# A change to a kernel

A Trainium2 kernel in raw Bass. Each change is traced through the code before it is run; then its result is given, and at the end why.

## The inputs

From the reference program:

~~~python
D_MODEL = 1024
BATCH = 1
SEQ = 256
DEPTH = 2
DEC_BATCH = 1
DEC_SEQ = 512
PAST_LEN = 128
GRID_W = 64
HEAD_DIM = 64
BRANCH_WIDTH = 256
N_BRANCHES = 4
NA_HEADS = 4
NA_KH_MAX = 8
NA_KW = 16
NA_QBLK_W = 16
NA_KBLK_W = NA_QBLK_W + NA_KW
ML_HEADS = 4
ML_CHUNK = 64
ML_N_GATES = 4
CONV_WIDTH = 31
ATT_Q_HEADS = 4
ATT_KV_HEADS = 2
ATT_GROUP = ATT_Q_HEADS // ATT_KV_HEADS
ATT_QBLK = 128
ROPE_THETA = 10000.0
ROPE_AXIS_DIM = HEAD_DIM // 2
MOE_GROUPS = 4
MOE_EXPERTS_PER_GROUP = 4
MOE_N_EXPERTS = MOE_GROUPS * MOE_EXPERTS_PER_GROUP
MOE_TOP_K = 2
MOE_D_EXPERT = 256
NORM_EPS = 1e-6
NEG_INF = -1e30
F32 = jnp.float32
NA_COLS = 3 * NA_HEADS * HEAD_DIM
ML_COLS = 4 * ML_HEADS * HEAD_DIM + ML_N_GATES * ML_HEADS
CONV_COLS = 2 * BRANCH_WIDTH
ATT_COLS = (ATT_Q_HEADS + 2 * ATT_KV_HEADS) * HEAD_DIM
IN_COLS = NA_COLS + ML_COLS + CONV_COLS + ATT_COLS
kernel_name = 'hybrid_bidir_encoder_na_mlstm_conv_gqa_hmoe'
~~~

The reference program's inputs, by name, type and shape:

~~~text
x_prompt: float32 [1, 256, 1024]
x_sample: float32 [1, 512, 1024]
norm_mix_g: float32 [2, 1024]
w_in: float32 [2, 1024, 2832]
na_rpb: float32 [2, 4, 15, 31]
ml_gate_b: float32 [2, 4, 4]
ml_norm_g: float32 [2, 256]
conv_dw_w: float32 [2, 31, 256]
conv_dw_b: float32 [2, 256]
conv_norm_g: float32 [2, 256]
conv_norm_b: float32 [2, 256]
att_q_norm_g: float32 [2, 64]
att_k_norm_g: float32 [2, 64]
w_branch: float32 [2, 4, 256, 1024]
w_gate: float32 [2, 1024, 4096]
b_gate: float32 [2, 4096]
w_out: float32 [2, 1024, 1024]
norm_ffn_g: float32 [2, 1024]
moe_w_group: float32 [2, 1024, 4]
moe_b_group: float32 [2, 4]
moe_w_expert: float32 [2, 1024, 4, 4]
moe_b_expert: float32 [2, 4, 4]
moe_w1: float32 [2, 16, 1024, 256]
moe_w3: float32 [2, 16, 1024, 256]
moe_w2: float32 [2, 16, 256, 1024]
final_norm_g: float32 [1024]
~~~

## The kernel

This version passes the check below. Parts that the changes do not touch are left out, as marked.

~~~python
from contextlib import ExitStack
import numpy as np
import concourse.bass as bass
from concourse import mybir
F32 = mybir.dt.float32
ALU = mybir.AluOpType
ACT = mybir.ActivationFunctionType
AX = mybir.AxisListType
P = 128
D = 1024
KD = D // P
L = 2
GROUPS = [(0, 2), (2, 4)]
T = sum(n for _, n in GROUPS)
TOK = T * P
HALF = TOK // 2
GRID = 64
HD = 64
BW = 256
HEADS = 4
TAPS = 31
PAD = TAPS // 2
NBR = 4
# ... lines 24 to 29 stand in the diff
MIX_CHUNKS = 14
CW = KD * 512
EW = KD * 2 * DE + 2 * D
SEGS = [(0, 256, 0), (256, 512, 256 + PAD)]
CONV_OUT = TOK + PAD
CONV_IN = TOK + 3 * PAD
ATT_UNITS = T * HEADS
PP_GMIX, PP_GFFN, PP_CW, PP_CB, PP_GB, PP_BG = 0, 8, 16, 78, 80, 81
# ... lines 38 to 45 stand in the diff
    def __call__(self, ins, sem=None):
        sem = self.chain if sem is None else sem
        ins.then_inc(sem, 1)
        self.n[sem.num] = self.n.get(sem.num, 0) + 1
        self.eng.wait_ge(sem, self.n[sem.num])
# ... lines 51 to 53 left out
CHUNK_NAMES = ["cv", "at", "gate0", "gate1", "gate2", "ml", "mo", "na", "nv", "gate3", "gate4", "gate5", "gate6",
# ... lines 55 to 58 left out
def schedule():
    steps, count, at = [], {}, {}
    def add(kind, *key):
        i = count.get(kind, 0)
        count[kind] = i + 1
# ... lines 64 to 112 left out
            gate()
            add("ml", g, h)
    add("mnorm")
# ... lines 116 to 122 stand in the diff
        units_of[kind] = i + 1
    last_proj = {}
    for kind, i, key in steps:
        if kind == "proj":
            last_proj[chunk_of(*key)] = i
    tt, ts_, stt = nc.vector.tensor_tensor, nc.vector.tensor_scalar, nc.vector.scalar_tensor_tensor
    reduce_, scan, activate = nc.vector.tensor_reduce, nc.vector.tensor_tensor_scan, nc.scalar.activation
    ctx = ExitStack()
    with ctx:
        def sb(name, shape):
            return ctx.enter_context(nc.sbuf_tensor(name, shape, F32))
        def once(name):
            return ctx.enter_context(nc.semaphore(name))
        layer_sems = []
        def sem(name):
            s = ctx.enter_context(nc.semaphore(name))
            layer_sems.append(s.num)
            return s
        x = sb("x", [P, T, D])
        hT = sb("hT", [P, KD, TOK])
        ring = sb("ring", [P, 2, CW])
        wide = sb("wide", [P, CW])
        reg_a = sb("reg_a", [P, 4608])
# ... lines 146 to 148 left out
        consts = sb("consts", [P, C_N])
        rows = sb("rows", [P, R_N])
        pp = sb("pp", [P, PP_N])
        prob = sb("prob", [P, 2, 512])
        probT = sb("probT", [P, 2, 512])
        outb = sb("outb", [P, 2, BW])
        am_rows = sb("am_rows", [P, TOK])
        dg = sb("dg", [P, 512])
        ones = sb("ones", [P, 4])
# ... lines 158 to 169 stand in the diff
        naqk = reg_a[:, 0:4 * TOK].rearrange("p (j t) -> p j t", j=4)
        nav = reg_a[:, 3072:4608].rearrange("p (t c) -> p t c", t=T)
        hm = reg_a[:, 0:1536].rearrange("p (t c) -> p t c", t=T)
# ... lines 173 to 177 left out
        mT = reg_b[:, 0:KD * TOK].rearrange("p (k t) -> p k t", k=KD)
        rope_tmp = oT[:, 0:3, :].rearrange("p a (b c) -> p (a b) c", c=384)
        cvt = oT[:, 0:2, :].rearrange("p a (b c) -> p (a b) c", c=BW)
# ... lines 181 to 187 stand in the diff
        am = small[:, 200:248].rearrange("p (t d h) -> p t d h", t=T, d=2)
        em = small[:, 248:296].rearrange("p (t d h) -> p t d h", t=T, d=2)
        den = small[:, 296:304].rearrange("p (d t) -> p d t", d=2)
        den2 = small[:, 304:312].rearrange("p (d t) -> p d t", d=2)
# ... lines 192 to 199 stand in the diff
        expert_in = [sem("expert_in0"), sem("expert_in1")]
        proj_mm, turn_mm, score_mm, pt_mm, pv_mm = (sem("proj_mm"), sem("turn_mm"), sem("score_mm"), sem("pt_mm"),
                                                    sem("pv_mm"))
        decay_mm, mlpv_mm = sem("decay_mm"), sem("mlpv_mm")
        a_mix, proj_ev, turn_ev, exp_done, pt_ev = (sem("a_mix"), sem("proj_ev"), sem("turn_ev"), sem("exp_done"),
                                                    sem("pt_ev"))
        gate_out = [sem("gate_out0"), sem("gate_out1")]
        ctanh_done, lsig_ln, decay_done = sem("ctanh_done"), sem("lsig_ln"), sem("decay_done")
        v_mix, glu_done, rope_done, conv_done, cz_done, cn_done = (
            sem("v_mix"), sem("glu_done"), sem("rope_done"), sem("conv_done"), sem("cz_done"), sem("cn_done"))
        max_done, head_done, score_free, bias_done = sem("max_done"), sem("head_done"), sem("score_free"), sem("bias_done")
        lsig_min, rows_done, masked, mlh_done, mn_done = (sem("lsig_min"), sem("rows_done"), sem("masked"),
                                                          sem("mlh_done"), sem("mn_done"))
        mix_var, mix_rs = sem("mix_var"), sem("mix_rs")
# ... lines 214 to 224 stand in the diff
                sp.dma_start(consts[:, :], consts_in).then_inc(inputs_in, 16)
                sp.dma_start(x[:, 0:2, :], x_prompt.rearrange("b (t p) d -> p (b t) d", p=P)).then_inc(inputs_in, 16)
                sp.dma_start(x[:, 2:6, :], x_sample.rearrange("b (t p) d -> p (b t) d", p=P)).then_inc(inputs_in, 16)
# ... lines 228 to 233 stand in the diff
                pool.wait_ge(setup_done, 3)
# ... lines 235 to 241 stand in the diff
                @block.sync
                def _(sp):
                    read_params(sp)
                    if turned is None:
                        for t in range(T):
                            sp.wait_ge(h_done, t + 1)
                            y, r = (y_prompt, t) if t < 2 else (y_sample, t - 2)
                            sp.dma_start(y[0, r * P:(r + 1) * P, :], hb[:, t % 2, :]).then_inc(stored[t % 2], 16)
                        for s in range(2):
                            sp.wait_ge(stored[s], 16 * (T // 2))
                @block.scalar
                def _(act):
                    done = Tally(act, a_chain)
                    for t in range(T):
                        done(activate(squares, x[:, t, :], ACT.Square, accum_out=msq[:, t:t + 1]),
                             sq_done if t == T - 1 else a_chain)
                @block.gpsimd
                def _(pool):
                    pool.wait_ge(var_done, 1)
                    nc.gpsimd.tensor_tensor(rstd[:, 0:T], msq[:, 8:8 + T], nhalf[:, 0:T], ALU.pow).then_inc(rs_done, 1)
                @block.vector
                def _(dve):
# ... lines 264 to 277 stand in the diff
                    scale(0)
                    for t in range(T):
                        if t + 1 < T:
# ... lines 281 to 286 stand in the diff
                               ALU.mult).then_inc(ht_ev, 1)
                if turned is None:
                    return
                @block.tensor
                def _(pe):
                    for t in range(T):
                        pe.wait_ge(h_done, t + 1)
                        for q in range(2):
                            if t >= 2:
# ... lines 296 to 302 stand in the diff
                         ).then_inc(chunk_in[c % 2], 16)
        def wait_chunk(pe, c):
            pe.wait_ge(chunk_in[c % 2], 16 * (c // 2 + 1))
# ... lines 306 to 311 left out
        def mix_tensor(pe):
            def proj(i, name, u):
# ... lines 314 to 318 left out
                for k in range(KD):
                    st = dict(start=(k == 0), stop=(k == KD - 1))
                    if name in ("cv", "na", "ml", "mg", "gate"):
                        j, hf = (u // 2 % 4, u % 2) if name != "mg" else (2, u)
                        mm = nc.tensor.matmul(bank[i % 2][:, 0:HALF], w[:, k, j * P:(j + 1) * P],
                                              hT[:, k, hf * HALF:(hf + 1) * HALF], **st)
                    else:
                        n = BW if name == "mo" else 512
                        mm = nc.tensor.matmul(bank[i % 2][:, 0:n], hT[:, k, u * P:(u + 1) * P], w[:, k, 0:n], **st)
# ... lines 328 to 425 left out
        def mix_scalar(act):
# ... lines 427 to 463 left out
            def exp(i, name, tile, h):
                S = GROUPS[tile_group(tile)][1] * P
# ... lines 466 to 472 left out
            def ptrans(i, name, tile, h):
                S = GROUPS[tile_group(tile)][1] * P
# ... lines 475 to 501 left out
            def decay(i, g, h, d):
                first, n = GROUPS[g]
                S = n * P
# ... lines 505 to 527 left out
        def mix_vector(dve):
# ... lines 529 to 563 left out
            def score(i, name, tile, h):
                S = GROUPS[tile_group(tile)][1] * P
# ... lines 566 to 581 left out
                if h == 0 and (name, tile) not in (("at", 0), ("at", 1)):
                    prev = (name, tile - 2) if tile >= 2 else ("at", tile + 4)
# ... lines 584 to 626 left out
            def decay(i, g, h, d):
                n = GROUPS[g][1]
                S = n * P
# ... lines 630 to 635 left out
            def ml(i, g, h):
                nonlocal s_next
                first, n = GROUPS[g]
                S = n * P
# ... lines 640 to 681 left out
                def _(sp):
                    for c in range(MIX_CHUNKS):
                        if c >= 2:
                            sp.wait_ge(proj_mm, last_proj[c - 2] + 1)
                        load_chunk(sp, layer, c)
                        if c == 1:
                            sp.dma_start(wide[:, :], bias_in[bass.ds(layer, 1)].rearrange("a p n -> (a p) n")
                                         ).then_inc(bias_in_sem, 16)
                @block.gpsimd
                def _(pool):
                    for r, n in enumerate([36, T, 24]):
                        pool.wait_ge(mix_var, r + 1)
                        nc.gpsimd.tensor_tensor(rstd[:, 0:n], msq[:, 0:n], nhalf[:, 0:n], ALU.pow).then_inc(mix_rs, 1)
# ... lines 695 to 697 left out
        def merge(layer):
# ... lines 699 to 702 left out
            with nc.Block() as block:
                @block.sync
                def _(sp):
                    for c in range(2):
                        sp.dma_start((wide[:, :], reg_a[:, 0:CW])[c], wb[bass.ds(layer * 2 + c, 1)]
                                     .rearrange("a p n -> (a p) n")).then_inc(wb_in[c], 16)
                    for s in range(2):
                        sp.wait_ge(gate_out[s], 16 * GATE_UNITS // 4)
                    for m in range(KD):
                        if m >= 2:
                            sp.wait_ge(gated, 8 * (m - 1))
                        sp.dma_start(ring[:, m % 2, 0:NBR * TOK].rearrange("p (n t) -> p n t", n=NBR),
                                     gate_dram[NBR * m:NBR * (m + 1)].rearrange("n p t -> p n t")
                                     ).then_inc(gates_back[m % 2], 16)
                    sp.dma_start(wr_sb[:, :, :].rearrange("p k n -> p (k n)"),
                                 wr[bass.ds(layer, 1)].rearrange("a p n -> (a p) n")).then_inc(wr_in, 16)
                    for c in range(MIX_CHUNKS, CHUNKS):
                        sp.wait_ge(gated, 8 * (KD - 1 + c - MIX_CHUNKS))
                        load_chunk(sp, layer, c)
                @block.tensor
                def _(pe):
                    for q, (m, n, hf) in enumerate(units):
# ... lines 725 to 727 left out
                        for k in range(2):
                            mm = nc.tensor.matmul(bank[q % 8][:, 0:HALF],
# ... lines 730 to 733 left out
                    for o in range(2 * T):
# ... lines 735 to 739 left out
                        for k in range(KD):
                            mm = nc.tensor.matmul(bank[o % 4][:, :], mT[:, k, t * P:(t + 1) * P], w[:, k, :],
                                                  start=(k == 0), stop=(k == KD - 1))
                        mm.then_inc(out_mm, 1)
# ... lines 744 to 749 stand in the diff
                        gate = ring[:, m % 2, n * TOK + hf * HALF:n * TOK + (hf + 1) * HALF]
                        to, tmp = mT[:, m, half[hf]], dg[:, 0:HALF]
                        done(stt(tmp if n else to, gate, 1.0, bank[q % 8][:, 0:HALF], ALU.add, ALU.mult), gated)
                        if n:
                            done(tt(to, to, tmp, ALU.add), merged if n == NBR - 1 else None)
                    for o in range(2 * T):
                        c, t = o // T, o % T
                        dve.wait_ge(out_mm, o + 1)
# ... lines 758 to 787 stand in the diff
                    pe.wait_ge(wr_in, 16)
                    for t in range(T):
                        for k in range(KD):
# ... lines 791 to 857 stand in the diff
                    done(reduce_(ein, prod.rearrange("p t g j -> p t j g"), AX.X, ALU.add))
                    done(reduce_(top1, ein, AX.X, ALU.max))
                    first_of(ein, top1, first1)
# ... lines 861 to 894 stand in the diff
                sp.dma_start(rows[:, :], rows_in[bass.ds(layer, 1), :].to_broadcast([P, R_N])).then_inc(params_in, 16)
# ... lines 896 to 901 stand in the diff
            return read
        with nc.Fori(0, L) as layer:
            normalised("norm1", read_layer_params(layer), PP_GMIX, sem)
            mix(layer)
            merge(layer)
            normalised("norm2", read_first_experts(layer), PP_GFFN, sem)
            experts(layer)
            first, last = min(layer_sems), max(layer_sems)
            assert last - first + 1 == len(layer_sems)
# ... lines 911 to 914 left out
def constants():
    c = np.zeros((P, C_N), np.float32)
    c[:, C_ID:C_ID + P] = np.eye(P)
    p = np.arange(P)
    inv = np.float32(10000.0) ** (-np.arange(0, HD // 2, 2, dtype=np.float32) / np.float32(HD // 2))
    for tile in range(T):
        tok = (tile - GROUPS[tile_group(tile)][0]) * P + p
        pos = np.stack([tok // GRID, tok % GRID], -1).astype(np.float32)
        ang = (pos[:, :, None] * inv.astype(np.float32)).astype(np.float32)
        cos, sin = np.cos(ang), np.sin(ang)
        c[:, C_COS + HD * tile:C_COS + HD * (tile + 1)] = np.concatenate([cos, cos], -1).reshape(P, HD)
        c[:, C_SIN + HD * tile:C_SIN + HD * (tile + 1)] = np.concatenate([-sin, sin], -1).reshape(P, HD)
    q, k = (p % GRID)[:, None], np.arange(GRID)[None]
    start = np.clip(q - 8, 0, GRID - 16)
    c[:, C_WIN:C_WIN + GRID] = np.where((k >= start) & (k < start + 16), 0.0, NEG)
# ... lines 930 to 936 stand in the diff
    w = a["w_in"]
    na, ml, gt, cv, at = 0, 768, 768 + 1024, 768 + 1040, 768 + 1040 + 512
    last = np.zeros((L, D, 512), w.dtype)
# ... lines 940 to 951 left out
    wd = np.stack([kp(chunks[name]) for name in CHUNK_NAMES], 1).reshape(L * CHUNKS, P, CW)
    wb = a["w_branch"].reshape(L, NBR, 2, P, 2, 512).transpose(0, 4, 3, 1, 2, 5).reshape(L * 2, P, CW)
    w13 = np.concatenate([a["moe_w1"], a["moe_w3"]], 3).reshape(L * NE, D, 2 * DE)
    w2 = a["moe_w2"].reshape(L * NE, 2, P, D).transpose(0, 2, 1, 3).reshape(L * NE, P, 2 * D)
    we = np.concatenate([kp(w13), w2], 2)
    wr = kp(np.concatenate([a["moe_w_group"], a["moe_w_expert"].reshape(L, D, NE)], 2))
    turned = lambda v, n: v.reshape(L, n, P).transpose(0, 2, 1)
# ... lines 959 to 968 left out
    side = np.arange(2)[:, None]
    r = np.clip(np.arange(16)[None] - side, 0, 14)
# ... lines 971 to 977 stand in the diff
    nc = bacc.Bacc("TRN2", target_bir_lowering=False, num_devices=1)
    arrays, args = {}, []
    for name, a in laid_out({k: np.asarray(v) for k, v in inputs.items()}).items():
        a = np.ascontiguousarray(a)
# ... lines 982 to 987 stand in the diff
    program(nc, *args)
    r = run_bass_kernel_spmd(nc, [arrays], core_ids=[0])
    return tuple(r.results[0][name] for name in outs)
~~~

## The check

Each version is built for the chip and then run in the instruction-level simulator with its race detector on. The run must end, and the outputs must be finite and agree with the reference within bounds. A version can fail by a data race, a semaphore race, a deadlock, NaN or inf, wrong values, a read of memory that it has not written, or a refusal by the build. The simulator fills memory that was never written with NaN and refuses most reads of bytes that still belong to an earlier tile.

## Change 1, to the kernel above

~~~diff
--- before.py
+++ after.py
@@ -24,6 +24,10 @@
 NG = 4
 NE = 16
 DE = 256
+TOP = 2
+SPARE = 12
+assert TOP * TOK // (P + 1) <= SPARE
+BLOCKS = NE + SPARE
 EPS = 1e-6
 NEG = -1e30
 CHUNKS = 16
@@ -38,8 +42,8 @@
 PP_N = 113
 R_ATT, R_ML, R_CG, R_CB, R_MOE = 0, 384, 640, 896, 1152
 R_N = 1172
-C_ID, C_COS, C_SIN, C_WIN, C_TRI, C_IOTA = 0, 128, 512, 896, 960, 1216
-C_N = 1220
+C_ID, C_COS, C_SIN, C_WIN, C_TRI, C_IOTA, C_E128, C_BEFORE = 0, 128, 512, 896, 960, 1216, 1228, 1244
+C_N = 1372
 class Tally:
     def __init__(self, eng, chain):
         self.eng, self.chain, self.n = eng, chain, {}
@@ -116,7 +120,7 @@
     turns("ml")
     assert next(gates_left, None) is None
     return steps, at
-def program(nc, x_prompt, x_sample, wd, wb, we, wr, pp_in, rows_in, fin_in, bias_in, consts_in, gate_dram, y_prompt, y_sample):
+def program(nc, x_prompt, x_sample, wd, wb, we, wr, pp_in, rows_in, fin_in, bias_in, ffn_in, consts_in, gate_dram, blocks, y_prompt, y_sample):
     steps, at = schedule()
     units_of = {}
     for kind, i, key in steps:
@@ -158,12 +162,16 @@
         gbuf = sb("gbuf", [P, 2, TOK])
         wr_sb = sb("wr_sb", [P, KD, NG + NE])
         small = sb("small", [P, 1024])
+        slots = ctx.enter_context(nc.sbuf_tensor("slots", [P, T * TOP], mybir.dt.uint32))
+        table = ctx.enter_context(nc.sbuf_tensor("table", [P, SPARE + 1], mybir.dt.int32))
         ident = consts[:, C_ID:C_ID + P]
         cos = consts[:, C_COS:C_COS + 384].rearrange("p (t d) -> p t d", t=T)
         sin = consts[:, C_SIN:C_SIN + 384].rearrange("p (t d) -> p t d", t=T)
         win = consts[:, C_WIN:C_WIN + GRID]
         tri = consts[:, C_TRI:C_TRI + 256].rearrange("p (d t) -> p d t", d=2)
-        iota4 = consts[:, C_IOTA:C_IOTA + 4]
+        iota = consts[:, C_IOTA:C_IOTA + SPARE]
+        e128 = consts[:, C_E128:C_E128 + NE]
+        before = consts[:, C_BEFORE:C_BEFORE + P]
         cvag = reg_a[:, 0:4 * TOK].rearrange("p (j t) -> p j t", j=4)
         cvy = reg_a[:, 0:2 * CONV_OUT].rearrange("p (j t) -> p j t", j=2)
         cvz = reg_a[:, 3072:4608].rearrange("p (t c) -> p t c", t=T)
@@ -181,7 +189,7 @@
         top_rows, sum_rows = oT[:, 2, :], oT[:, 3, :]
         bias_tab = wide[:, :].rearrange("p (h r c) -> p h r c", h=HEADS, r=16)
         mlw = wide[:, :].rearrange("p (d j t) -> p d j t", d=2, j=4)
-        tanh_buf = [prob[:, 0, 0:HALF], prob[:, 1, 0:HALF], probT[:, 0, 0:HALF], probT[:, 1, 0:HALF]]
+        h_rows = ring[:, :, :].rearrange("p a b -> p (a b)")[:, 0:T * D].rearrange("p (t d) -> p t d", t=T)
         slot_w = [oT[:, :, :].rearrange("p a b -> p (a b)")[:, 0:EW], reg_b[:, 0:EW]]
         msq, rstd, nhalf = small[:, 0:64], small[:, 64:128], small[:, 128:192]
         negm, rsum, rrec = small[:, 192:194], small[:, 194:196], small[:, 196:197]
@@ -192,8 +200,8 @@
         lmean = small[:, 312:318]
         bg_half = small[:, 320:352]
         rt = small[:, 352:1024]
-        comb = small[:, 928:1024].rearrange("p (t e) -> p t e", t=T)
         bank = [ctx.enter_context(nc.psum_tensor(f"bank{i}", [P, 512], F32)) for i in range(8)]
+        rows_init = once("rows_init")
         inputs_in, setup_done, stored = once("inputs_in"), once("setup_done"), [once("stored0"), once("stored1")]
         chunk_in = [sem("chunk_in0"), sem("chunk_in1")]
         params_in, bias_in_sem, wb_in, wr_in = sem("params_in"), sem("bias_in"), [sem("wb_in0"), sem("wb_in1")], sem("wr_in")
@@ -214,11 +222,16 @@
         v_merge, bgh_done, branch_mm = sem("v_merge"), sem("bgh_done"), sem("branch_mm")
         gates_back = [sem("gates_back0"), sem("gates_back1")]
         gated, merged, out_mm, out_ev = sem("gated"), sem("merged"), sem("out_mm"), sem("out_ev")
-        v_route, route_mm, route_diff, route_exp, comb_done = (
-            sem("v_route"), sem("route_mm"), sem("route_diff"), sem("route_exp"), sem("comb_done"))
-        v_exp, up_mm, th_done, hid_done, hid_mm, hid_ev = (sem("v_exp"), sem("up_mm"), sem("th_done"), sem("hid_done"),
-                                                           sem("hid_mm"), sem("hid_ev"))
-        down_mm, y_ev = sem("down_mm"), sem("y_ev")
+        v_route, route_mm, route_diff, route_exp, assigned = (
+            sem("v_route"), sem("route_mm"), sem("route_diff"), sem("route_exp"), sem("assigned"))
+        rank_mm, slots_done, table_done, ffn_row_in = sem("rank_mm"), sem("slots_done"), sem("table_done"), sem("ffn_row")
+        scattered, block_in = sem("scattered"), [sem("block_in0"), sem("block_in1")]
+        xt_mm, xt_ev, up_mm, th_done = sem("xt_mm"), sem("xt_ev"), sem("up_mm"), sem("th_done")
+        v_exp, hid_done, hid_mm, hid_ev = sem("v_exp"), sem("hid_done"), sem("hid_mm"), sem("hid_ev")
+        down_mm, y_ev, y_out = sem("down_mm"), sem("y_ev"), [sem("y_out0"), sem("y_out1")]
+        results_out = sem("results_out")
+        y_free = sem("y_free")
+        gathered = [sem(f"gathered{t}") for t in range(T)]
         with nc.Block() as block:
             @block.sync
             def _(sp):
@@ -228,6 +241,9 @@
                 sp.wait_ge(inputs_in, 48)
             @block.gpsimd
             def _(pool):
+                pool.wait_ge(inputs_in, 48)
+                for b in range(BLOCKS):
+                    pool.dma_start(blocks[b * P:(b + 1) * P, :], x[:, b % T, :]).then_inc(rows_init, 16)
                 pool.memset(nhalf, -0.5).then_inc(setup_done, 1)
                 pool.memset(ones[:, :], 1.0).then_inc(setup_done, 1)
                 pool.memset(cvx[:, :, :], 0.0).then_inc(setup_done, 1)
@@ -235,7 +251,9 @@
         def normalised(name, read_params, turned, register):
             a_chain, sq_done, var_done, rs_done, h_done, ht_mm, ht_ev = (
                 register(f"{name}_{s}") for s in ("chain", "sq", "var", "rs", "h", "ht_mm", "ht_ev"))
-            hb = reg_a[:, 0:2 * D].rearrange("p (s d) -> p s d", s=2)
+            rows_kept = turned == PP_GFFN
+            hb = h_rows if rows_kept else reg_a[:, 0:2 * D].rearrange("p (s d) -> p s d", s=2)
+            nb = T if rows_kept else 2
             squares = reg_a[:, 2 * D:3 * D]
             gain_row = reg_a[:, 3 * D:4 * D]
             with nc.Block() as block:
@@ -264,14 +282,19 @@
                     dve.wait_ge(sq_done, 1)
                     ts_(msq[:, 8:8 + T], msq[:, 0:T], 1.0 / D, EPS, ALU.mult, ALU.add).then_inc(var_done, 1)
                     dve.wait_ge(rs_done, 1)
-                    dve.wait_ge(params_in if turned is not None else inputs_in, 32 if turned is not None else 64)
+                    if turned is None:
+                        dve.wait_ge(inputs_in, 64)
+                    elif rows_kept:
+                        dve.wait_ge(ffn_row_in, 16)
+                    else:
+                        dve.wait_ge(params_in, 32)
                     def scale(t):
-                        if t >= 2 and turned is not None:
+                        if t >= nb and turned is not None:
                             dve.wait_ge(ht_mm, 2 * (t - 1))
                         if t >= 2 and turned is None:
                             dve.wait_ge(stored[t % 2], 16 * (t // 2))
-                        if turned is None:
-                            stt(hb[:, t % 2, :], x[:, t, :], rstd[:, t:t + 1], gain_row, ALU.mult,
+                        if turned is None or rows_kept:
+                            stt(hb[:, t % nb, :], x[:, t, :], rstd[:, t:t + 1], gain_row, ALU.mult,
                                 ALU.mult).then_inc(h_done, 1)
                         else:
                             ts_(hb[:, t % 2, :], x[:, t, :], rstd[:, t:t + 1], None, ALU.mult).then_inc(h_done, 1)
@@ -281,6 +304,11 @@
                             scale(t + 1)
                         for q in range(2 if turned is not None else 0):
                             dve.wait_ge(ht_mm, 2 * t + q + 1)
+                            if rows_kept:
+                                nc.vector.tensor_copy(hT[:, 4 * q:4 * q + 4, t * P:(t + 1) * P],
+                                                      bank[(2 * t + q) % 4][:, :].rearrange("p (k c) -> p k c", k=4)
+                                                      ).then_inc(ht_ev, 1)
+                                continue
                             tt(hT[:, 4 * q:4 * q + 4, t * P:(t + 1) * P],
                                bank[(2 * t + q) % 4][:, :].rearrange("p (k c) -> p k c", k=4),
                                pp[:, turned + 4 * q:turned + 4 * q + 4].unsqueeze(2).to_broadcast([P, 4, P]),
@@ -296,7 +324,7 @@
                                 pe.wait_ge(ht_ev, 2 * t + q - 3)
                             for k in range(4):
                                 mm = nc.tensor.transpose(bank[(2 * t + q) % 4][:, k * P:(k + 1) * P],
-                                                         hb[:, t % 2, (4 * q + k) * P:(4 * q + k + 1) * P], ident)
+                                                         hb[:, t % nb, (4 * q + k) * P:(4 * q + k + 1) * P], ident)
                             mm.then_inc(ht_mm, 1)
         def load_chunk(sp, layer, c):
             sp.dma_start(ring[:, c % 2, :], wd[bass.ds(layer * CHUNKS + c, 1)].rearrange("a p n -> (a p) n")
@@ -744,6 +772,7 @@
                 @block.vector
                 def _(dve):
                     done = Tally(dve, v_merge)
+                    dve.wait_ge(rows_init, 16 * BLOCKS)
                     for q, (m, n, hf) in enumerate(units):
                         dve.wait_ge(gates_back[m % 2], 16 * (m // 2 + 1))
                         dve.wait_ge(branch_mm, q + 1)
@@ -758,30 +787,59 @@
                         xs = x[:, t, c * 512:(c + 1) * 512]
                         done(stt(xs, bank[o % 4][:, :], 0.5, xs, ALU.mult, ALU.add), out_ev)
         def experts(layer):
-            def wexp(s):
-                w13 = slot_w[s][:, 0:KD * 2 * DE].rearrange("p (k n) -> p k n", k=KD)
-                w2 = slot_w[s][:, KD * 2 * DE:EW].rearrange("p (k n) -> p k n", k=2)
-                return w13, w2
+            flat = hT[:, :, :].rearrange("p a b -> p (a b)")
+            x_in = [flat[:, s * D:(s + 1) * D] for s in range(2)]
+            xT = [flat[:, (2 + s) * D:(3 + s) * D].rearrange("p (k c) -> p k c", k=KD) for s in range(2)]
+            y_sb = [flat[:, (4 + s) * D:(5 + s) * D] for s in range(2)]
+            up_w = [slot_w[s][:, 0:KD * 2 * DE].rearrange("p (k n) -> p k n", k=KD) for s in range(2)]
+            down_w = [slot_w[s][:, KD * 2 * DE:EW].rearrange("p (k n) -> p k n", k=2) for s in range(2)]
+            hidb = [prob[:, s, 0:DE] for s in range(2)]
+            thb = [prob[:, s, DE:2 * DE] for s in range(2)]
+            hidT = [probT[:, s, 0:DE].rearrange("p (k c) -> p k c", k=2) for s in range(2)]
+            ring_flat = ring[:, :, :].rearrange("p a b -> p (a b)")
+            def y_back(t, c):
+                i = TOP * t + c
+                return ring_flat[:, i * D:(i + 1) * D] if i < 8 else wide[:, (i - 8) * D:(i - 7) * D]
             lg = rt[:, 0:120].rearrange("p (t e) -> p t e", t=T)
             g6 = lambda a: a.unsqueeze(2).to_broadcast([P, T, NG])
             col = lambda o: rt[:, o:o + T]
             four = lambda o: rt[:, o:o + 24].rearrange("p (t g) -> p t g", t=T)
             gl, el = lg[:, :, 0:NG], lg[:, :, NG:NG + NE]
             gmax, gsum, top1, top2, w1, w2, ex = (col(120 + 6 * i) for i in range(7))
-            dexp = rt[:, 168:198].rearrange("p (t c) -> p t c", t=T)
-            group1, first1, first2, ein, masked_e, cand, c4 = (four(200 + 24 * i) for i in range(7))
-            prod = rt[:, 400:496].rearrange("p (t g j) -> p t g j", t=T, g=NG)
-            nbody = 2 * T
-            hidb = [prob[:, 0, 0:DE], prob[:, 1, 0:DE]]
-            thb = [prob[:, 0, DE:2 * DE], prob[:, 1, DE:2 * DE]]
-            hidT = [probT[:, i, 0:DE].rearrange("p (k c) -> p k c", k=2) for i in range(2)]
+            group_exp, group1, first1, first2, ein, masked_e, cand = (four(168 + 24 * i) for i in range(7))
+            prod = rt[:, 336:432].rearrange("p (t g j) -> p t g j", t=T, g=NG)
+            part = lambda o, n: reg_a[:, o:o + n]
+            by_e = lambda a: a.rearrange("p (t e) -> p t e", t=T)
+            one1, one2, both, where, over = (part(96 * i, 96) for i in range(5))
+            rank, count = part(480, 96), part(576, NE)
+            spare, spare_sum, jump = part(592, NE), part(608, NE), part(624, NE)
+            slot_f = part(640, T * TOP).rearrange("p (t c) -> p t c", c=TOP)
+            below = part(656, SPARE * NE).rearrange("p (j e) -> p j e", j=SPARE)
+            table_f, more = part(848, SPARE + 1), part(864, SPARE // 2)
             with nc.Block() as block:
                 @block.sync
                 def _(sp):
-                    with sp.Fori(1, NE // 2) as e2:
-                        for s in range(2):
-                            sp.wait_ge(down_mm, e2 * nbody + s * T - T)
-                            sp.dma_start(slot_w[s], we[bass.ds(layer * NE + e2 * 2 + s, 1)]
+                    sp.wait_ge(scattered, 16 * T * TOP)
+                    sp.wait_ge(table_done, 1)
+                    pairs = sp.value_load(table[0:1, SPARE:SPARE + 1], min_val=NE // 2 + 1, max_val=BLOCKS // 2)
+                    def rows_of(pair, s):
+                        sp.dma_start(x_in[s], blocks.rearrange("(b p) d -> b p d", p=P)[bass.ds(pair * 2 + s, 1)]
+                                     .rearrange("a p d -> (a p) d")).then_inc(block_in[s], 16)
+                    for s in range(2):
+                        sp.dma_start(x_in[s], blocks[s * P:(s + 1) * P, :]).then_inc(block_in[s], 16)
+                    with sp.Fori(1, NE // 2) as pair:
+                        for s in range(2):
+                            sp.wait_ge(down_mm, pair * 2 + s - 1)
+                            rows_of(pair, s)
+                            sp.dma_start(slot_w[s], we[bass.ds(layer * NE + pair * 2 + s, 1)]
+                                         .rearrange("a p n -> (a p) n")).then_inc(expert_in[s], 16)
+                    with sp.Fori(NE // 2, pairs) as pair:
+                        for s in range(2):
+                            e = sp.value_load(table[0:1, bass.ds((pair - NE // 2) * 2 + s, 1)], min_val=0,
+                                              max_val=NE - 1)
+                            sp.wait_ge(down_mm, pair * 2 + s - 1)
+                            rows_of(pair, s)
+                            sp.dma_start(slot_w[s], we[bass.ds(layer * NE + e, 1)]
                                          .rearrange("a p n -> (a p) n")).then_inc(expert_in[s], 16)
                 @block.tensor
                 def _(pe):
@@ -791,67 +849,117 @@
                             mm = nc.tensor.matmul(bank[0][:, t * 20:(t + 1) * 20], hT[:, k, t * P:(t + 1) * P],
                                                   wr_sb[:, k, :], start=(k == 0), stop=(k == KD - 1))
                     mm.then_inc(route_mm, 1)
-                    pe.wait_ge(comb_done, 1)
-                    def up(e2, v):
-                        s, t = v // T, v % T
-                        if t == 0:
-                            pe.wait_ge(expert_in[s], 16 * e2 + 16)
-                        pe.wait_ge(hid_done, e2 * nbody + v + 1)
-                        for k in range(KD):
-                            mm = nc.tensor.matmul(bank[v % 2][:, :], hT[:, k, t * P:(t + 1) * P], wexp(s)[0][:, k, :],
-                                                  start=(k == 0), stop=(k == KD - 1))
-                        mm.then_inc(up_mm, 1)
-                    def down(e2, v):
-                        s = v // T
-                        pe.wait_ge(hid_done, e2 * nbody + v + 3)
-                        pe.wait_ge(hid_ev, e2 * nbody + v + 1)
-                        for k in range(2):
-                            mm = nc.tensor.transpose(bank[2 + v % 2][:, k * P:(k + 1) * P],
-                                                     hidb[v % 2][:, k * P:(k + 1) * P], ident)
-                        mm.then_inc(hid_mm, 1)
-                        pe.wait_ge(hid_ev, e2 * nbody + v + 3)
-                        pe.wait_ge(y_ev, e2 * nbody + v + 1)
-                        for c in range(2):
+                    pe.wait_ge(assigned, 1)
+                    every = ones[:, 0:1].to_broadcast([P, P])
+                    for t in range(T + 1):
+                        o = bank[1][:, NE * t:NE * (t + 1)]
+                        for u in range(t):
+                            mm = nc.tensor.matmul(o, every, both[:, NE * u:NE * (u + 1)], start=(u == 0),
+                                                  stop=(t == T and u == T - 1))
+                        if t < T:
+                            mm = nc.tensor.matmul(o, before, both[:, NE * t:NE * (t + 1)], start=(t == 0), stop=True)
+                    mm.then_inc(rank_mm, 1)
+                    pe.wait_ge(table_done, 1)
+                    pairs = pe.value_load(table[0:1, SPARE:SPARE + 1], min_val=NE // 2 + 1, max_val=BLOCKS // 2)
+                    with pe.Fori(0, pairs) as pair:
+                        b = lambda s, more: pair * 2 + (s + more)
+                        for s in range(2):
+                            pe.wait_ge(block_in[s], pair * 16 + 16)
+                            pe.wait_ge(y_ev, b(s, 1))
+                            for k in range(KD):
+                                mm = nc.tensor.transpose(bank[2 + 2 * s + k // 4][:, (k % 4) * P:(k % 4 + 1) * P],
+                                                         x_in[s][:, k * P:(k + 1) * P], ident)
+                            mm.then_inc(xt_mm, 1)
+                        for s in range(2):
+                            pe.wait_ge(expert_in[s], pair * 16 + 16)
+                            pe.wait_ge(xt_ev, b(s, 1))
+                            pe.wait_ge(hid_done, b(s, 1))
+                            for k in range(KD):
+                                mm = nc.tensor.matmul(bank[s][:, :], xT[s][:, k, :], up_w[s][:, k, :],
+                                                      start=(k == 0), stop=(k == KD - 1))
+                            mm.then_inc(up_mm, 1)
+                        for s in range(2):
+                            pe.wait_ge(hid_done, b(s, 3))
+                            pe.wait_ge(hid_ev, b(s, 1))
                             for k in range(2):
-                                mm = nc.tensor.matmul(bank[4 + 2 * (v % 2) + c][:, :], hidT[v % 2][:, k, :],
-                                                      wexp(s)[1][:, k, c * 512:(c + 1) * 512],
-                                                      start=(k == 0), stop=(k == 1))
-                        mm.then_inc(down_mm, 1)
-                    with pe.Fori(0, NE // 2) as e2:
-                        up(e2, 0)
-                        for v in range(nbody):
-                            if v + 1 < nbody:
-                                up(e2, v + 1)
-                            down(e2, v)
+                                mm = nc.tensor.transpose(bank[6 + s][:, k * P:(k + 1) * P],
+                                                         hidb[s][:, k * P:(k + 1) * P], ident)
+                            mm.then_inc(hid_mm, 1)
+                            pe.wait_ge(hid_ev, b(s, 3))
+                            for c in range(2):
+                                for k in range(2):
+                                    mm = nc.tensor.matmul(bank[2 + 2 * s + c][:, :], hidT[s][:, k, :],
+                                                          down_w[s][:, k, c * 512:(c + 1) * 512],
+                                                          start=(k == 0), stop=(k == 1))
+                            mm.then_inc(down_mm, 1)
                 @block.scalar
                 def _(act):
                     act.wait_ge(route_diff, 1)
-                    activate(dexp[:, :, 0:NG], dexp[:, :, 0:NG], ACT.Exp).then_inc(route_exp, 1)
+                    activate(group_exp, group_exp, ACT.Exp).then_inc(route_exp, 1)
                     act.wait_ge(route_diff, 2)
                     activate(ex, ex, ACT.Exp).then_inc(route_exp, 1)
                     act.sem_inc(hid_ev, 2)
-                    with act.Fori(0, NE // 2) as e2:
-                        for v in range(nbody):
-                            act.wait_ge(up_mm, e2 * nbody + v + 1)
-                            act.wait_ge(hid_done, e2 * nbody + v + 1)
-                            activate(thb[v % 2], bank[v % 2][:, 0:DE], ACT.Tanh, scale=0.5).then_inc(th_done, 1)
-                            act.wait_ge(hid_mm, e2 * nbody + v + 1)
-                            activate(hidT[v % 2], bank[2 + v % 2][:, 0:DE].rearrange("p (k c) -> p k c", k=2),
+                    act.wait_ge(table_done, 1)
+                    pairs = act.value_load(table[0:1, SPARE:SPARE + 1], min_val=NE // 2 + 1, max_val=BLOCKS // 2)
+                    with act.Fori(0, pairs) as pair:
+                        b = lambda s, more: pair * 2 + (s + more)
+                        for s in range(2):
+                            act.wait_ge(xt_mm, b(s, 1))
+                            activate(xT[s][:, 0:4, :], bank[2 + 2 * s][:, :].rearrange("p (k c) -> p k c", k=4), ACT.Copy)
+                            activate(xT[s][:, 4:8, :], bank[3 + 2 * s][:, :].rearrange("p (k c) -> p k c", k=4),
+                                     ACT.Copy).then_inc(xt_ev, 1)
+                        for s in range(2):
+                            act.wait_ge(up_mm, b(s, 1))
+                            act.wait_ge(hid_done, b(s, 1))
+                            activate(thb[s], bank[s][:, 0:DE], ACT.Tanh, scale=0.5).then_inc(th_done, 1)
+                        for s in range(2):
+                            act.wait_ge(hid_mm, b(s, 1))
+                            activate(hidT[s], bank[6 + s][:, 0:DE].rearrange("p (k c) -> p k c", k=2),
                                      ACT.Copy).then_inc(hid_ev, 1)
+                @block.gpsimd
+                def _(pool):
+                    pool.wait_ge(rows_init, 16 * BLOCKS)
+                    pool.wait_ge(slots_done, 1)
+                    for t in range(T):
+                        for c in range(TOP):
+                            i = TOP * t + c
+                            pool.indirect_dma_start(
+                                out=blocks, out_offset=bass.IndirectOffsetOnAxis(ap=slots[:, i:i + 1], axis=0),
+                                in_=h_rows[:, t, :], in_offset=None).then_inc(scattered, 16)
+                    pool.sem_inc(y_free, 2)
+                    pool.wait_ge(table_done, 1)
+                    pairs = pool.value_load(table[0:1, SPARE:SPARE + 1], min_val=NE // 2 + 1, max_val=BLOCKS // 2)
+                    with pool.Fori(0, pairs) as pair:
+                        for s in range(2):
+                            pool.wait_ge(y_ev, pair * 2 + (s + 3))
+                            pool.dma_start(blocks.rearrange("(b p) d -> b p d", p=P)[bass.ds(pair * 2 + s, 1)]
+                                           .rearrange("a p d -> (a p) d"), y_sb[s]).then_inc(y_out[s], 16)
+                        for s in range(2):
+                            pool.wait_ge(y_out[s], pair * 16 + 16)
+                            pool.sem_inc(y_free, 1)
+                    pool.sem_inc(results_out, 1)
+                    pool.wait_ge(results_out, 1)
+                    for t in range(T):
+                        for c in range(TOP):
+                            i = TOP * t + c
+                            pool.indirect_dma_start(
+                                out=y_back(t, c), out_offset=None, in_=blocks,
+                                in_offset=bass.IndirectOffsetOnAxis(ap=slots[:, i:i + 1], axis=0)
+                            ).then_inc(gathered[t], 16)
                 @block.vector
                 def _(dve):
                     done = Tally(dve, v_route)
                     def first_of(src, best, to):
                         done(tt(cand, src, g6(best), ALU.is_equal))
                         done(ts_(cand, cand, -16.0, 16.0, ALU.mult, ALU.add))
-                        done(tt(cand, cand, iota4.unsqueeze(1).to_broadcast([P, T, NG]), ALU.add))
+                        done(tt(cand, cand, iota[:, 0:NG].unsqueeze(1).to_broadcast([P, T, NG]), ALU.add))
                         done(reduce_(ex, cand, AX.X, ALU.min))
                         done(tt(to, cand, g6(ex), ALU.is_equal))
                     dve.wait_ge(route_mm, 1)
                     done(tt(lg, bank[0][:, 0:120].rearrange("p (t e) -> p t e", t=T),
                             rows[:, R_MOE:R_MOE + 20].unsqueeze(1).to_broadcast([P, T, 20]), ALU.add))
                     done(reduce_(gmax, gl, AX.X, ALU.max))
-                    done(tt(dexp[:, :, 0:NG], gl, g6(gmax), ALU.subtract), route_diff)
+                    done(tt(group_exp, gl, g6(gmax), ALU.subtract), route_diff)
                     first_of(gl, gmax, group1)
                     by_group = group1.unsqueeze(3).to_broadcast([P, T, NG, 4])
                     done(tt(prod, el.rearrange("p t (g j) -> p t g j", g=NG), by_group, ALU.mult))
@@ -861,34 +969,65 @@
                     done(stt(masked_e, first1, NEG, ein, ALU.mult, ALU.add))
                     done(reduce_(top2, masked_e, AX.X, ALU.max))
                     first_of(masked_e, top2, first2)
+                    for one, first in ((one1, first1), (one2, first2)):
+                        done(tt(one.rearrange("p (t g j) -> p t g j", t=T, g=NG), by_group,
+                                first.unsqueeze(2).to_broadcast([P, T, NG, 4]), ALU.mult))
+                    done(tt(both, one1, one2, ALU.add), assigned)
                     dve.wait_ge(route_exp, 1)
-                    done(reduce_(gsum, dexp[:, :, 0:NG], AX.X, ALU.add))
+                    done(reduce_(gsum, group_exp, AX.X, ALU.add))
                     done(tt(ex, top2, top1, ALU.subtract), route_diff)
                     dve.wait_ge(route_exp, 2)
                     done(ts_(w1, ex, 1.0, 2.0, ALU.add, ALU.mult))
                     done(tt(w1, w1, gsum, ALU.mult))
                     done(nc.vector.reciprocal(w1, w1))
                     done(tt(w2, w1, ex, ALU.mult))
-                    done(tt(first1, first1, g6(w1), ALU.mult))
-                    done(tt(first2, first2, g6(w2), ALU.mult))
-                    done(tt(c4, first1, first2, ALU.add))
-                    done(tt(comb.rearrange("p t (g j) -> p t g j", g=NG), by_group,
-                            c4.unsqueeze(2).to_broadcast([P, T, NG, 4]), ALU.mult), comb_done)
+                    dve.wait_ge(rank_mm, 1)
+                    done(nc.vector.tensor_copy(reg_a[:, 480:592], bank[1][:, 0:112]))
+                    done(ts_(spare, count, float(P), None, ALU.is_gt))
+                    for j in range(2, T):
+                        done(stt(spare, count, float(P * j), spare, ALU.is_gt, ALU.add))
+                    done(scan(spare_sum, ones[:, 0:1].to_broadcast([P, NE]), spare, 0.0, ALU.mult, ALU.add))
+                    done(tt(jump, spare_sum, spare, ALU.subtract))
+                    done(stt(jump, jump, float(P), e128, ALU.mult, ALU.subtract))
+                    done(ts_(jump, jump, float(P * (NE - 1)), None, ALU.add))
+                    per_e = lambda a: a.unsqueeze(1).to_broadcast([P, T, NE])
+                    done(ts_(over, rank, float(P), None, ALU.is_ge))
+                    done(tt(by_e(over), by_e(over), per_e(jump), ALU.mult))
+                    done(tt(where, rank, over, ALU.add))
+                    done(tt(by_e(where), by_e(where), per_e(e128), ALU.add))
+                    for c, one in enumerate((one1, one2)):
+                        done(tt(over, one, where, ALU.mult))
+                        done(reduce_(slot_f[:, :, c], by_e(over), AX.X, ALU.add))
+                    done(nc.vector.tensor_copy(slots[:, :].rearrange("p (t c) -> p t c", c=TOP), slot_f), slots_done)
+                    done(tt(below, spare_sum.unsqueeze(1).to_broadcast([P, SPARE, NE]),
+                            iota.unsqueeze(2).to_broadcast([P, SPARE, NE]), ALU.is_le))
+                    done(reduce_(table_f[:, 0:SPARE], below, AX.X, ALU.add))
+                    done(ts_(table_f[:, 0:SPARE], table_f[:, 0:SPARE], float(NE - 1), None, ALU.min))
+                    done(ts_(more, iota[:, 0:SPARE // 2], 2.0, spare_sum[:, NE - 1:NE], ALU.mult, ALU.is_lt))
+                    done(reduce_(table_f[:, SPARE:SPARE + 1], more, AX.X, ALU.add))
+                    done(ts_(table_f[:, SPARE:SPARE + 1], table_f[:, SPARE:SPARE + 1], 1.0, float(NE // 2), ALU.max,
+                             ALU.add))
+                    done(nc.vector.tensor_copy(table[:, :], table_f), table_done)
                     dve.sem_inc(hid_done, 2)
                     dve.sem_inc(y_ev, 2)
-                    with dve.Fori(0, NE // 2) as e2:
-                        for v in range(nbody):
-                            s, t = v // T, v % T
-                            dve.wait_ge(th_done, e2 * nbody + v + 1)
-                            stt(thb[v % 2], thb[v % 2], 1.0, bank[v % 2][:, 0:DE], ALU.add, ALU.mult).then_inc(v_exp, 1)
-                            dve.wait_ge(v_exp, e2 * nbody + v + 1)
-                            stt(hidb[v % 2], bank[v % 2][:, DE:2 * DE], comb[:, t, bass.ds(e2 * 2 + s, 1)], thb[v % 2],
-                                ALU.mult, ALU.mult).then_inc(hid_done, 1)
-                            dve.wait_ge(down_mm, e2 * nbody + v + 1)
+                    pairs = dve.value_load(table[0:1, SPARE:SPARE + 1], min_val=NE // 2 + 1, max_val=BLOCKS // 2)
+                    with dve.Fori(0, pairs) as pair:
+                        b = lambda s, more: pair * 2 + (s + more)
+                        for s in range(2):
+                            dve.wait_ge(th_done, b(s, 1))
+                            stt(thb[s], thb[s], 1.0, bank[s][:, 0:DE], ALU.add, ALU.mult).then_inc(v_exp, 1)
+                            dve.wait_ge(v_exp, b(s, 1))
+                            tt(hidb[s], bank[s][:, DE:2 * DE], thb[s], ALU.mult).then_inc(hid_done, 1)
+                        for s in range(2):
+                            dve.wait_ge(down_mm, b(s, 1))
+                            dve.wait_ge(y_free, b(s, 1))
                             for c in range(2):
-                                xs = x[:, t, c * 512:(c + 1) * 512]
-                                ins = tt(xs, bank[4 + 2 * (v % 2) + c][:, :], xs, ALU.add)
+                                ins = nc.vector.tensor_copy(y_sb[s][:, c * 512:(c + 1) * 512], bank[2 + 2 * s + c][:, :])
                             ins.then_inc(y_ev, 1)
+                    for t in range(T):
+                        dve.wait_ge(gathered[t], 16 * TOP)
+                        for c, w in enumerate((w1, w2)):
+                            done(stt(x[:, t, :], y_back(t, c), w[:, t:t + 1], x[:, t, :], ALU.mult, ALU.add))
         def read_layer_params(layer):
             def read(sp):
                 sp.dma_start(pp[:, :], pp_in[bass.ds(layer, 1)].rearrange("a p n -> (a p) n")).then_inc(params_in, 16)
@@ -896,6 +1035,8 @@
             return read
         def read_first_experts(layer):
             def read(sp):
+                sp.dma_start(reg_a[:, 3 * D:4 * D], ffn_in[bass.ds(layer, 1), :].to_broadcast([P, D])
+                             ).then_inc(ffn_row_in, 16)
                 for s in range(2):
                     sp.dma_start(slot_w[s], we[bass.ds(layer * NE + s, 1)].rearrange("a p n -> (a p) n")
                                  ).then_inc(expert_in[s], 16)
@@ -930,7 +1071,9 @@
     s, t = p[:, None], p[None]
     c[:, C_TRI:C_TRI + P] = np.where(s > t, -NEG, 0.0)
     c[:, C_TRI + P:C_TRI + 2 * P] = np.where(s < t, -NEG, 0.0)
-    c[:, C_IOTA:C_IOTA + 4] = np.arange(4)
+    c[:, C_IOTA:C_IOTA + SPARE] = np.arange(SPARE)
+    c[:, C_E128:C_E128 + NE] = P * np.arange(NE)
+    c[:, C_BEFORE:C_BEFORE + P] = p[:, None] < p[None]
     return c
 def laid_out(a):
     kp = lambda w: np.moveaxis(w.reshape(w.shape[0], KD, P, -1), 1, 2).reshape(w.shape[0], P, -1)
@@ -971,7 +1114,7 @@
     bias = a["na_rpb"][:, :, r[:, :, None, None], off[None, None]]
     bias = bias.transpose(0, 2, 4, 1, 3, 5).reshape(L, P, CW)
     return dict(x_prompt=a["x_prompt"], x_sample=a["x_sample"], wd=wd, wb=wb, we=we, wr=wr, pp=pp, rows=rows,
-                fin=a["final_norm_g"].reshape(1, D), bias=bias, consts=constants())
+                fin=a["final_norm_g"].reshape(1, D), bias=bias, ffn=a["norm_ffn_g"], consts=constants())
 def kernel(**inputs):
     import concourse.bacc as bacc
     from concourse.bass_utils import run_bass_kernel_spmd
@@ -982,6 +1125,7 @@
         arrays[f"in_{name}"] = a
         args.append(nc.dram_tensor(f"in_{name}", a.shape, mybir.dt.from_np(a.dtype), kind="ExternalInput").ap())
     args.append(nc.dram_tensor("gate_dram", (KD * NBR, P, TOK), F32, kind="Internal").ap())
+    args.append(nc.dram_tensor("blocks", (BLOCKS * P, D), F32, kind="Internal").ap())
     outs = {"y_prompt": (1, 256, D), "y_sample": (1, 512, D)}
     for name, shape in outs.items():
         args.append(nc.dram_tensor(name, shape, F32, kind="ExternalOutput").ap())
~~~

### Trace

1. Hunks in order.
   - Constants: SPARE=12, BLOCKS=28; consts grows from 1220 to 1372 columns (iota 12, e128 16, before 128).
   - `program` gains `ffn_in` and DRAM `blocks`.
   - New SBUF `slots` (uint32 [P,12]) and `table` (int32 [P,13]); `tanh_buf` and `comb` go; `h_rows` aliases `ring`.
   - Semaphores: `rows_init` is made with `once`; the rest with `sem`.
   - Setup: Pool copies x into all 28 blocks.
   - `normalised`: norm2 keeps six rows in `h_rows` and applies the gain from `reg_a[3D:4D]`.
   - `merge`: Vector waits `rows_init`.
   - `experts`: rewritten as route, rank, scatter, a loop over block pairs, gather and combine.
   - Host: constants, `ffn`, `blocks`.

2. Arguments. `laid_out` ends fin, bias, ffn, consts; the signature has `fin_in, bias_in, ffn_in, consts_in, gate_dram, blocks`. They agree. Columns: 1216+12=1228, +16=1244, +128=1372=C_N. Uses of `tanh_buf` in lines left out cannot be judged; none is printed.

3. Setup. Is x loaded when Pool copies it, and stable until the copies end? Pool waits `inputs_in` 48, which is three DMAs of 16. The first printed write of x is in merge, after `dve.wait_ge(rows_init, 16 * BLOCKS)` = 448. Scatter waits 448 too. `rows_init` is not a layer semaphore, so the same wait holds in layer 1 as well. Every row of `blocks` is therefore written and finite before any block load.

4. norm2. `h_rows` takes 6*1024=6144 of the ring's 8192 columns; the ring's last chunks were read in merge, a finished block. With nb=6 no slot is reused, so the skipped `ht_mm` wait loses nothing. The gain row lands in reg_a 3072:4096; `squares` is 2048:3072, disjoint. Vector waits `ffn_row_in` 16. The branch `rows_kept` still increments `ht_ev` once per q.

5. Rank matmuls. Could the `start` flags in bank 1 destroy an open sum? Seven groups of 16 columns are issued strictly one after another. The Trainium skill's PSUM page says that `first_mm` clears the bits of the bank, not its data, so finished groups keep their values, and each later group opens with its own start. For t=0 `before` starts; for t=3 u=0 starts and `before` adds; t=6 has u=0..5 only. `before[k,m]` is k<m, so with lhsT.T@rhs row m gets the tokens before it. Columns 0:96 are ranks and 96:112 counts; the copy to reg_a 480:592 matches `rank` and `count`. Pieces of reg_a end at 870 with no overlap: below 656..848, table_f 848..861, more 864..870.

6. Slots. `spare` counts j=1 (is_gt 128) and j=2..5. An expert with count 300 gets 2. jump = 128*before_e - 128e + 1920. Rank 130, e=3, two earlier spares: 130 + (256-384+1920) + 384 = 2306 = block 18, row 2, the third spare block. That is right. Total spares are at most 1536//129=11, so the top row is below 3584. Each token has two distinct experts, as the second mask subtracts 1e30, so all 1536 slots differ; the indirect writes have no repeated index.

7. Table. below[j,e] = prefix[e] <= j; its sum is the owner of spare j, clipped to 15. `more` sums to ceil(total/2); max 1, plus 8: pairs runs from 9 to 14, inside the stated bounds. The last spare index is (13-8)*2+1=11, inside 12. Every engine that loads `pairs` does so after `table_done`, SP and Pool included; Vector has waited its own tally.

8. Aliases of hT. x_in takes 0:2048, xT 2048:4096, y_sb 4096:6144 of 6144. Routing reads hT; do block loads wait for it? SP waits `scattered` 192, Pool scatters after `slots_done`, and Vector reached that after `route_mm`. ACT and Vector writes hang on those loads in turn.

9. Pair loop, PE. Trip 0, s=0: `block_in` 16, `y_ev` 1 (preset 2). Trip 1, s=0 wants `y_ev` 3, which is the evacuation of block 0 from banks 2 and 3. Trip 8, s=1 wants 18 = 2+16, block 15 evacuated. Transposes use banks 2 to 5; down reuses them only after `xt_ev`. ACT increments `xt_ev` on the second of two copies; the PSUM page calls its queue strict FIFO and engine increments fire on completion. Up banks 0 and 1 wait `hid_done` 2p+s+1, the previous block of that slot. Banks 6 and 7 wait `hid_ev` likewise.

10. Reuse of buffers. thb[s]: ACT waits `hid_done` b(s,1), after Vector's last read. hidT[s] and xT[s] are rewritten after a later PE increment, and matmuls complete in program order. hidb[s] follows `th_done`, behind the next up. slot_w[s] and x_in[s]: SP at pair 1, s=0 waits `down_mm` 1, meaning block 0 is finished; at pair 9, s=1 it waits 18, block 17 of the previous trip is the eighteenth. Only one load per slot is in flight per semaphore.

11. Is there a cycle through `y_free`? Preset 2; trip p, slot s asks 2p+s+1. Pool issues both stores before waiting `y_out`. The store for s=1 needs `y_ev` of this pair, which needs only the earlier pair's releases. Vector's hidb for both slots needs up for both, and PE issues both before the hidden transposes. No circular wait.

12. DRAM order. The store of block b follows its load through PE and Vector. Gathers follow Pool's own `y_out` waits of the last pair, where both slots reach their full count. Gathers land in ring 0:8192 and wide 0:4096; scatter's reads of ring ended at `scattered`. Vector waits 32 per `gathered[t]`, the full sum of two DMAs.

13. Values. w1 = 1/(2*(1+ex)*gsum) carries the half of the tanh form; hid drops comb, and the combine multiplies w1 or w2 per token. Unused rows carry finite stale data and are never gathered. SBUF growth is about 0.7 KiB.

14. Forecast. No fault found. The riskiest access is Vector's rewrite of y_sb[s] while the store may still read it, closed by `dve.wait_ge(y_free, b(s, 1))` behind Pool's `pool.wait_ge(y_out[s], pair * 16 + 16)`. What remains is the left-out use of names and the detector's treatment of indirect writes. A pass is expected.

Verdict before the run: it passes the check (chance of passing: 77 in 100).

### Result

The version failed with a semaphore race.

~~~text
SemaphoreRace: Pool (I-6517) drains, which waits for semaphore $166 scattered to reach 384, the software DGE's count for the DMAs it queued on it, but the semaphore is at 192 after being decremented or cleared without a dma_reset: on hardware Pool is still waiting (dma_reset the semaphore before clearing it).
~~~

## Trying a fix

Pool drains while the software DGE's count for `scattered` asks for 384, but the semaphore holds 192. Each layer queues T * TOP = 12 indirect writes of 16, which is 192. `scattered` is made with `sem`, so it stands in `layer_sems`, whose range the left-out lines after the assert likely clear. Layer 1 brings the semaphore to 192 again, while the DGE has counted 2 * 192 = 384. The change set this off with `.then_inc(scattered, 16)` on Pool's DMAs. `y_out` and `gathered` have the same slip; `rows_init`, made with `once`, does not. A repair can reset the DGE's count together with the semaphores. The count of `y_out` depends on `pairs`, so fixed multiples per layer do not suit it; one reset of the range before the clear covers all of them.

~~~diff
--- before.py
+++ after.py
@@ -1050,4 +1050,5 @@
             first, last = min(layer_sems), max(layer_sems)
             assert last - first + 1 == len(layer_sems)
+            nc.gpsimd.dma_reset(range(first, last + 1))
             nc.gpsimd.sem_clear(range(first, last + 1))
             nc.all_engine_barrier()
~~~

Pool issues the reset after the last block of the layer, when its scatters, stores and gathers have been drained, and before the likely clear. Counts and semaphores then both start layer 1 at zero, so `scattered` should be asked for 192. `rows_init` lies outside the range and keeps 448. The risks are the form in which `dma_reset` takes its range, the order of the left-out clear, and a second fault hidden in layer 1. Chance of passing: 77 in 100.

The patched version passed the check.

The run confirms that one `dma_reset` over the range from `first` to `last` lets the check pass. The context lines of the patch print the clear that the try called likely: `nc.gpsimd.sem_clear(range(first, last + 1))` follows the assert, and the reset stands directly before it. The run does not show that `y_out` and `gathered` would have failed by themselves; the patched version was not run on a chip. The patch cures the fault and gives up no printed overlap or part of the change. The range also takes in layer semaphores that no printed Pool DMA increments.

## Why change 1 failed

The deciding rule comes from the message: a semaphore that the software DGE counts must be reset there before it is cleared, since its running count otherwise survives the clear. Before the change no printed line issued a DMA from Pool, so among the printed lines the clear met no such count. For the chip, the message says that Pool would still be waiting; this was not run.

The trace in hindsight. Step 3 came nearest: "`rows_init` is not a layer semaphore, so the same wait holds in layer 1 as well". The same question was never put to the other semaphores that Pool DMAs increment. Step 8 closed `scattered` at 192 and step 12 closed `y_out` and `gathered` at one layer's counts, and neither asked whether the software DGE's count also starts afresh. Step 11's absence of a cycle covers a single layer only.

Printed lines showed the risk: `layer_sems.append(s.num)`, `first, last = min(layer_sems), max(layer_sems)`, and three uses of `sem(...)` for DMAs issued by `pool`, beside `rows_init = once("rows_init")`. Step 14's "No fault found" was wrong: it named y_sb as the riskiest access and mentioned indirect writes, not the clear after each layer. The clear itself is printed only in the context of the patch. The recounted numbers of steps 6, 7, 9 and 13 hold.

To carry over. When a change issues DMAs from Pool inside a loop whose semaphores are cleared each trip, check for each semaphore that they increment whether it is cleared without `dma_reset`, and compare the software DGE's running count with its value in the second trip.
